# A change to a kernel

A Trainium2 kernel in Tile. Each change is traced through the code before it is run; then its result is given, and at the end why.

## The inputs

From the reference program:

~~~python
D_MODEL = 2048
BATCH = 1
SEQ = 256
DEPTH = 1
CHUNK = 64
CONV_W = 3
D_CONV = D_MODEL
N_HEADS = 16
N_KV_HEADS = 4
HEAD_DIM = 128
GROUP = N_HEADS // N_KV_HEADS
D_ATTN = N_HEADS * HEAD_DIM
D_KV = N_KV_HEADS * HEAD_DIM
IDX_HEADS = 16
IDX_DIM = 64
IDX_W_SCALE = (IDX_HEADS * IDX_DIM) ** -0.5
TOPK_MAX = 256
Q_BLOCK = 128
D_FF = 5632
ALPHA = (2.0 * DEPTH) ** 0.25
BETA = (8.0 * DEPTH) ** -0.25
LN_EPS = 1e-5
N_MOD = 6
_IN_SIZES = (D_CONV, D_CONV, D_CONV,
             D_ATTN, D_KV, D_KV,
             IDX_HEADS * IDX_DIM, IDX_DIM, IDX_HEADS,
             D_MODEL, D_MODEL)
D_IN = sum(_IN_SIZES)
kernel_name = "hybrid_shortconv_dsa_convffn_deepnorm_adaln"
_first_inputs = setup_inputs
_narrow_inputs = setup_inputs
~~~

The reference program's inputs, by name, type and shape:

~~~text
x: float32 [1, 256, 2048]
c: float32 [1, 2048]
w_cond: float32 [1, 2048, 12288]
b_cond: float32 [1, 12288]
w_in: float32 [1, 2048, 14416]
conv_a: float32 [1, 3, 2048]
idx_kn_g: float32 [1, 64]
idx_kn_b: float32 [1, 64]
w_a: float32 [1, 2048, 2048]
w_b: float32 [1, 2048, 2048]
w_o: float32 [1, 2048, 2048]
ln1_g: float32 [1, 2048]
ln1_b: float32 [1, 2048]
w_up: float32 [1, 2048, 11264]
conv_f: float32 [1, 3, 5632]
w_down: float32 [1, 5632, 2048]
ln2_g: float32 [1, 2048]
ln2_b: float32 [1, 2048]
~~~

## The kernel

This version passes the check below. Lines that stand in the diff are not repeated here, as marked.

~~~python
from contextlib import ExitStack
import numpy as np
import concourse.bass as bass
import concourse.tile as tile
from concourse import mybir
from concourse._compat import with_exitstack
from concourse.masks import make_identity
F32 = mybir.dt.float32
F32R = mybir.dt.float32r
AF = mybir.ActivationFunctionType
ALU = mybir.AluOpType
AX = mybir.AxisListType
P = 128
D = 2048
S = 256
KB = D // P
NT = S // P
G4 = 4
DFF = 5632
NFF = DFF // P
FF1 = 24
HEADS, KVH, HD = 16, 4, 128
IH, IDIM = 16, 64
TOPK = 64
CHUNK = 64
EPS = 1e-5
ALPHA = 2.0 ** 0.25
LOGIT_SCALE = HD ** -0.5
IDX_SCALE = (IH * IDIM) ** -0.5
# ... lines 30 to 37 stand in the diff
    PSUM = bass.MemoryType.PSUM
    const = ctx.enter_context(tc.tile_pool(name="const", bufs=1))
    wts = ctx.enter_context(tc.tile_pool(name="wts", bufs=1))
    acts = ctx.enter_context(tc.tile_pool(name="acts", bufs=1))
    tmp = ctx.enter_context(tc.tile_pool(name="tmp", bufs=1))
    psum = ctx.enter_context(tc.tile_pool(name="psum", bufs=1, space=PSUM))
    def row(ap, n0, n):
        return bass.AP(tensor=ap.tensor, offset=ap.offset + n0, ap=[[0, P], [1, n]])
    def act(name, dt=F32):
        return acts.tile([P, G4, S], dt, tag="act", bufs=25, name=name)
    def bank(name):
        return psum.tile([P, 512], F32, tag="mm", bufs=5, name=name)
    def abank(name):
        return psum.tile([P, 512], F32, tag="at", bufs=3, name=name)
    def raw(src, width=D):
        r = wts.tile([P, D], F32, tag="raw", bufs=4, name="raw")
        nc.sync.dma_start(r[:, :width], src)
        return r
    def unit(src, width=D):
        r = raw(src, width)
        hi = wts.tile([P, D], F32R, tag="hi", bufs=3, name="hi")
        nc.scalar.copy(hi[:, :width], r[:, :width])
        lo = wts.tile([P, D], F32R, tag="lo", bufs=3, name="lo")
        nc.vector.tensor_sub(lo[:, :width], r[:, :width], hi[:, :width].bitcast(F32))
        return hi, lo
    def split(hi, lo, x):
        nc.scalar.copy(hi, x)
        nc.vector.tensor_sub(lo, x, hi.bitcast(F32))
    class Split:
        def __init__(self, name, n=KB):
            self.name, self.hi, self.lo, self.n = name, [], [], n
        def parts(self, b):
            g, i = divmod(b, G4)
            if g == len(self.hi):
# ... lines 72 to 113 stand in the diff
    def cond(p, k):
        r = raw(t["w_cond"][p * KB + k])
        nc.vector.scalar_tensor_tensor(
            r, r, 1.0, c_b, op0=ALU.mult, op1=ALU.mult, accum_out=mod[:, p, k:k + 1])
        one = 0.0 if p in (0, 3) else 1.0
        nc.vector.tensor_scalar(
            mod[:, p, k:k + 1], mod[:, p, k:k + 1], bcond[:, p, k:k + 1], one,
            op0=ALU.add, op1=ALU.add)
    later = [(p, k) for p in (2, 3, 4, 5) for k in range(KB)]
    credit = [0.0]
    def background(rate):
        credit[0] += rate
        while credit[0] >= 1.0 and later:
# ... lines 127 to 231 stand in the diff
            per = 512 // nk
            lg = act("lg").rearrange("p a b -> p (a b)")[:, :4 * nk].rearrange("p (a b) -> p a b", a=4)
            for h0 in range(0, 4, per):
                ps = abank("lg")
                for i in range(per):
                    nc.tensor.matmul(
                        ps[:, i * nk:(i + 1) * nk], q[g][:, h0 + i, n * P:(n + 1) * P],
                        kT[:, g, :nk], start=True, stop=True)
                nc.vector.scalar_tensor_tensor(
                    lg[:, h0:h0 + per, :], ps.rearrange("p (a b) -> p a b", a=per), LOGIT_SCALE,
                    off[n][:, None, :].to_broadcast([P, per, nk]), op0=ALU.mult, op1=ALU.add)
            mx = tmp.tile([P, 4], F32, tag="mx", bufs=2, name="mx")
            nc.vector.tensor_reduce(mx, lg, axis=AX.X, op=ALU.max, negate=True)
            sm = tmp.tile([P, 4], F32, tag="sm", bufs=2, name="sm")
            for i in range(4):
                nc.scalar.activation(lg[:, i, :], lg[:, i, :], AF.Exp, bias=mx[:, i:i + 1],
                                     accum_out=sm[:, i:i + 1])
            nc.vector.reciprocal(sm, sm)
            for i in range(4):
                nc.vector.tensor_scalar_mul(lg[:, i, :], lg[:, i, :], sm[:, i:i + 1])
            po = abank("o")
            for k in range(n + 1):
                ps = abank("pT")
                for i in range(4):
                    nc.tensor.transpose(ps[:, i * P:(i + 1) * P], lg[:, i, k * P:(k + 1) * P], ident)
                pT = tmp.tile([P, 512], F32, tag="rl", bufs=3, name="pT")
                nc.scalar.copy(pT, ps)
# ... lines 259 to 362 stand in the diff
        nc.sync.dma_start(gr[:, 1, :], row(t["ln1_b"], c * 512, 512))
# ... lines 364 to 395 stand in the diff
                else:
# ... lines 397 to 410 stand in the diff
def _rows(w):
# ... lines 412 to 429 stand in the diff
        "w_b": _columns(a["w_b"][0]),
        "w_o": _rows(a["w_o"][0]),
        "ln1_cols": np.stack([a["ln1_g"][0], a["ln1_b"][0]]).reshape(2, KB, P).transpose(2, 0, 1),
        "ln1_g": a["ln1_g"][0],
        "ln1_b": a["ln1_b"][0],
        "w_up": _columns(a["w_up"][0]),
        "conv_f": a["conv_f"][0].reshape(3, NFF, P).transpose(2, 1, 0),
        "w_down": _rows(a["w_down"][0]),
        "ln2_g": a["ln2_g"][0],
        "ln2_b": a["ln2_b"][0],
    }
def build(shapes):
    import concourse.bacc as bacc
# ... lines 443 to 449 stand in the diff
    from concourse.bass_utils import run_bass_kernel_spmd
    arrays = {n: np.ascontiguousarray(v) for n, v in _layout({k: np.asarray(v) for k, v in inputs.items()}).items()}
    nc = build({n: v.shape for n, v in arrays.items()})
    r = run_bass_kernel_spmd(nc, [{f"in_{n}": v for n, v in arrays.items()}], core_ids=[0])
    return r.results[0]["out"].reshape(1, S, D)
~~~

## The check

Each version is built for the chip and then run in the instruction-level simulator with its race detector on. The run must end, and the outputs must be finite and agree with the reference within bounds. A version can fail by a data race, a semaphore race, a deadlock, NaN or inf, wrong values, a read of memory that it has not written, or a refusal by the build. The simulator fills memory that was never written with NaN and refuses most reads of bytes that still belong to an earlier tile. Tile gives a tile its slot at its first write; tiles of one tag take their slots in the order in which the code first writes them, while other ready work may be reordered; a deadlock over slots is found when the kernel is built. The race detector takes semaphore waits and drains, with what follows from them, as order. Queue order serves between TensorE's matmuls and transposes, except in the row-tile case below; on another engine it does not order a compute instruction's write after an earlier compute instruction's read, whatever the distance. It also counts as data races, when nothing orders them, two engines on one PSUM bank and 32-partition quadrant, reads included; two matmuls from different row tiles of one tiling mode into one bank and quadrant; and two Pool instructions in which different Q7 cores both read or both write the same 16 partitions, the cores being counted from each operand's start partition. A wait on an engine's compute instruction covers its earlier compute instructions. Most reads of SBUF or PSUM bytes last written under another tensor's name are refused, padding included.

## Change 1, to the kernel above

~~~diff
--- before.py
+++ after.py
@@ -30,8 +30,13 @@
 NEG = -3.0e38
 TAKEN = -3.3e38
 OFF = -1.0e37
+POOL1, POOL3, AH2, AH3, L3, L4 = 0,0,8,16,0,0
+PACE = 1,1,1,1,0
+NA = 8
+NSEG = 16
+SEGS = ((0, 2, 0, NA, 512), (2, 4, 0, NA, 512), (0, 4, NA, 16, 512), (4, 9, 0, 16, 256), (9, 16, 0, 16, 256))
 C_B, C_C, C_H, C_Q, C_K, C_V, C_QI, C_KI, C_GA, C_GB = (
-    0, 2048, 4096, 6144, 8192, 8704, 9216, 10240, 10240, 12288)
+    0, 2048, 4096, 6144, 8192, 8704, 9216, 10240, 10320, 12368)
 @with_exitstack
 def hybrid_block(ctx: ExitStack, tc: tile.TileContext, t, out):
     nc = tc.nc
@@ -72,42 +77,44 @@
                 self.hi.append(act(f"{self.name}h{g}", F32R))
                 self.lo.append(act(f"{self.name}l{g}", F32R))
             return self.hi[g][:, i, :], self.lo[g][:, i, :]
-    def wstat(ps, w, x, m=P):
-        hi, lo = w
+    def wstat(pss, ws, x, m=P):
         for k in range(KB):
             xh, xl = x.parts(k)
-            wh, wl = hi[:, k * m:(k + 1) * m], lo[:, k * m:(k + 1) * m]
-            nc.tensor.matmul(ps, wh, xh, start=k == 0, stop=False)
-            nc.tensor.matmul(ps, wh, xl, start=False, stop=False)
-            nc.tensor.matmul(ps, wl, xh, start=False, stop=k == KB - 1)
-    def xstat(ps, w, x, b0, first, last):
-        hi, lo = w
-        for i in range(G4):
-            xh, xl = x.parts(b0 + i)
-            wh, wl = hi[:, i * 512:(i + 1) * 512], lo[:, i * 512:(i + 1) * 512]
-            a, z = first and i == 0, last and i == G4 - 1
-            for n in range(NT):
-                s = slice(n * P, (n + 1) * P)
-                nc.tensor.matmul(ps[n], xh[:, s], wh, start=a, stop=False)
-                nc.tensor.matmul(ps[n], xh[:, s], wl, start=False, stop=False)
-                nc.tensor.matmul(ps[n], xl[:, s], wh, start=False, stop=z)
+            for ps, (hi, lo) in zip(pss, ws):
+                wh, wl = hi[:, k * m:(k + 1) * m], lo[:, k * m:(k + 1) * m]
+                nc.tensor.matmul(ps, wh, xh, start=k == 0, stop=False)
+                nc.tensor.matmul(ps, wh, xl, start=False, stop=False)
+                nc.tensor.matmul(ps, wl, xh, start=False, stop=k == KB - 1)
+    def xstat(ps, ws, x, b0, first, last):
+        for n in range(NT):
+            s = slice(n * P, (n + 1) * P)
+            for j, (hi, lo) in enumerate(ws):
+                for i in range(G4):
+                    xh, xl = x.parts(b0 + j * G4 + i)
+                    wh, wl = hi[:, i * 512:(i + 1) * 512], lo[:, i * 512:(i + 1) * 512]
+                    a = first and j == 0 and i == 0
+                    z = last and j == len(ws) - 1 and i == G4 - 1
+                    nc.tensor.matmul(ps[n], xh[:, s], wh, start=a, stop=False)
+                    nc.tensor.matmul(ps[n], xh[:, s], wl, start=False, stop=False)
+                    nc.tensor.matmul(ps[n], xl[:, s], wh, start=False, stop=z)
+    def groups(n, last):
+        return [(g, 1) for g in range(n)] if not last else [(g, 1) for g in range(n - 3)] + [(n - 3, 3)]
+    def row_of(cols, dst):
+        for g in range(4):
+            ps = abank("row")
+            for i in range(4):
+                k = 4 * g + i
+                nc.tensor.transpose(ps[:, i * P:(i + 1) * P], cols[:, k:k + 1].to_broadcast([P, P]), ident)
+            nc.scalar.copy(dst[g], ps)
+    c_col = const.tile([P, KB], F32)
+    nc.sync.dma_start(c_col, t["c"])
+    nc.scalar.activation(c_col, c_col, AF.Silu)
+    ident = const.tile([P, P], F32)
+    make_identity(nc, ident)
     c_b = tmp.tile([P, D], F32, tag="row", name="c_b")
-    nc.sync.dma_start(c_b, row(t["c"], 0, D))
-    nc.scalar.activation(c_b, c_b, AF.Silu)
+    row_of(c_col, [c_b[:, g * 512:(g + 1) * 512] for g in range(4)])
     bcond = const.tile([P, 6, KB], F32)
     nc.sync.dma_start(bcond, t["b_cond"])
-    ident = const.tile([P, P], F32)
-    make_identity(nc, ident)
-    conv_a = const.tile([P, KB, 3], F32)
-    nc.sync.dma_start(conv_a, t["conv_a"])
-    conv_f = const.tile([P, NFF, 3], F32)
-    nc.sync.dma_start(conv_f, t["conv_f"])
-    ln1 = const.tile([P, 2, KB], F32)
-    nc.sync.dma_start(ln1, t["ln1_cols"])
-    idx_gb = const.tile([P, 2, 2], F32)
-    nc.vector.memset(idx_gb, 0.0)
-    for j in range(2):
-        nc.sync.dma_start(idx_gb[64 * j:64 * j + 64, j, :], t["idx_gb"])
     mhalf = const.tile([P, 1], F32)
     nc.vector.memset(mhalf, -0.5)
     mod = const.tile([P, 6, KB], F32)
@@ -127,105 +134,189 @@
             credit[0] -= 1.0
             cond(*later.pop(0))
     u = Split("u")
-    for g in range(KB // G4):
-        xt = act(f"xt{g}")
-        nc.sync.dma_start(xt, t["x_t"][g])
-        for i in range(G4):
-            k = g * G4 + i
-            cond(0, k)
-            cond(1, k)
-            nc.vector.tensor_scalar(
-                xt[:, i, :], xt[:, i, :], mod[:, 1, k:k + 1], mod[:, 0, k:k + 1],
-                op0=ALU.mult, op1=ALU.add)
-            split(*u.parts(k), xt[:, i, :])
+    xt = {}
+    def modulated(k):
+        g, i = divmod(k, G4)
+        cond(0, k)
+        cond(1, k)
+        if i == 0:
+            xt[g] = act(f"xt{g}")
+            nc.sync.dma_start(xt[g], t["x_t"][g])
+        x, (hi, lo) = xt[g][:, i, :], u.parts(k)
+        nc.scalar.activation(x, x, AF.Identity, scale=mod[:, 1, k:k + 1], bias=mod[:, 0, k:k + 1])
+        nc.scalar.copy(hi, x)
+        nc.gpsimd.tensor_sub(lo, x, hi.bitcast(F32))
     def proj(c0, name):
         ps = bank(name)
-        wstat(ps[:, :S], unit(t["w_in"][c0]), u)
+        wstat([ps[:, :S]], [unit(t["w_in"][c0])], u)
         return ps
-    kw = tmp.tile([P, S], F32, tag="t1k", bufs=4, name="kw")
-    ps = bank("kw")
-    wstat(ps[:80, :S], unit(t["w_ki"], KB * 80), u, 80)
-    nc.scalar.copy(kw[:80], ps[:80, :S])
-    qi = [act(f"qi{g}") for g in range(2)]
-    for j in range(8):
-        ps = proj((C_QI) // P + j, "qi")
-        nc.scalar.copy(qi[j // 4][:, j % 4, :], ps[:, :S])
-    kT = act("kT")
-    for j in range(KVH):
-        ps = proj(C_K // P + j, "k")
-        nc.scalar.copy(kT[:, j, :], ps[:, :S])
-    q = []
-    for j in range(HEADS):
-        if j % G4 == 0:
-            q.append(act(f"q{j}"))
-        ps = proj(C_Q // P + j, "q")
-        nc.scalar.copy(q[-1][:, j % 4, :], ps[:, :S])
-        if j == 7:
-            vt = acts.tile([P, NT, 512], F32, tag="act", bufs=25, name="v")
-            pv = [bank("v0"), bank("v1")]
-            for g in range(4):
-                xstat(pv, unit(t["w_v"][g]), u, g * G4, g == 0, g == 3)
-            for n in range(NT):
-                nc.scalar.copy(vt[:, n, :], pv[n])
-    zz = tmp.tile([P, 2, P], F32, tag="t1k", bufs=4, name="zz")
-    nc.vector.memset(zz, 0.0)
-    kiT = tmp.tile([P, 2, S], F32, tag="kiT", name="kiT")
-    wi = tmp.tile([P, NT, IH], F32, tag="wi", name="wi")
+    qi, kT, q = [act(f"qi{g}") for g in range(2)], act("kT"), [act(f"q{g}") for g in range(4)]
+    vt = acts.tile([P, NT, 512], F32, tag="act", bufs=25, name="v")
+    cc, ch = [act(f"cc{g}") for g in range(4)], [act(f"ch{g}") for g in range(4)]
+    dst = qi + [kT, vt] + q + cc + ch
+    assert len(dst) == NSEG
+    def flat(x):
+        return x.rearrange("p a b -> p (a b)")
+    def seg_blocks(ps, w, k, i, n, c, first, last):
+        hi, lo = w
+        xh, xl = u.parts(k)
+        a = slice(i * n + c * P, i * n + (c + 1) * P)
+        nc.tensor.matmul(ps, hi[:, a], xh, start=first, stop=False, skip_group_check=True)
+        nc.tensor.matmul(ps, hi[:, a], xl, start=False, stop=False, skip_group_check=True)
+        nc.tensor.matmul(ps, lo[:, a], xh, start=False, stop=last, skip_group_check=True)
+    def seg_tokens(ps, w, k0, k1, n):
+        hi, lo = w
+        for m in range(NT):
+            s = slice(m * P, (m + 1) * P)
+            for k in range(k0, k1):
+                xh, xl = u.parts(k)
+                a = slice((k - k0) * n, (k - k0 + 1) * n)
+                nc.tensor.matmul(ps[m], xh[:, s], hi[:, a], start=k == k0, stop=False)
+                nc.tensor.matmul(ps[m], xh[:, s], lo[:, a], start=False, stop=False)
+                nc.tensor.matmul(ps[m], xl[:, s], hi[:, a], start=False, stop=k == k1 - 1)
+    done = [0]
+    def ahead(k):
+        while done[0] < k:
+            modulated(done[0])
+            done[0] += 1
+    def seg_unit(sg, j, w, ps):
+        k0, k1, u0, _, n = SEGS[sg]
+        if dst[u0 + j * n // 512] is vt:
+            f = [ps[0], ps[1]] if n == 512 else [ps[0][:, :256], ps[0][:, 256:]]
+            seg_tokens(f, w, k0, k1, n)
+            return
+        for c in range(n // P):
+            for k in range(k0, k1):
+                seg_blocks(ps[c // 2][:, c % 2 * S:(c % 2 + 1) * S], w, k, k - k0, n, c, k == k0, k == k1 - 1)
+    def seg_end(sg, j, ps):
+        k0, _, u0, _, n = SEGS[sg]
+        x = dst[u0 + j * n // 512]
+        for h, p in enumerate(ps):
+            if n == 256 and x is vt:
+                y, p = x[:, :, j % 2 * 256:(j % 2 + 1) * 256], p.rearrange("p (a b) -> p a b", a=2)
+            else:
+                b = h if n == 512 else j % 2
+                y = flat(x)[:, b * 512:(b + 1) * 512]
+            if k0 == 0:
+                nc.scalar.copy(y, p)
+            elif sg == 1 and (j + h) % 2 < POOL1 or sg == 3 and j % 4 < POOL3:
+                z = tmp.tile([P, 512], F32, tag="rl", bufs=3, name="part")
+                nc.scalar.copy(z, ps[h])
+                nc.gpsimd.tensor_add(y, y, z.rearrange("p (a b) -> p a b", a=2) if x is vt and n == 256 else z)
+            else:
+                nc.vector.tensor_add(y, y, p)
+    def segment(sg, to, each=None, lead=0):
+        k0, k1, u0, u1, n = SEGS[sg]
+        num = (u1 - u0) * 512 // n
+        start = max(done[0], k1)
+        if lead:
+            ws, pss = [], [[bank("s") for _ in range(n // 256)] for _ in range(lead)]
+            for k in range(k0, k1):
+                ahead(k + 1)
+                if k - k0 < lead:
+                    ws.append(unit(t[f"w_s{sg}"][k - k0], (k1 - k0) * n))
+                for j in range(lead):
+                    if j < len(ws):
+                        for kk in range(k0 if j == k - k0 else k, k + 1):
+                            for c in range(n // P):
+                                seg_blocks(pss[j][c // 2][:, c % 2 * S:(c % 2 + 1) * S], ws[j], kk, kk - k0, n, c,
+                                           kk == k0 and c % 2 == 0, kk == k1 - 1)
+        ahead(k1)
+        for j in range(num):
+            if j < lead:
+                ps = pss[j]
+            else:
+                w = unit(t[f"w_s{sg}"][j], (k1 - k0) * n)
+                ps = [bank("s") for _ in range(n // 256)]
+                seg_unit(sg, j, w, ps)
+            seg_end(sg, j, ps)
+            ahead(start + min(to - start, (to - start) * (j + 1 + PACE[sg]) // num))
+            if each:
+                each(j)
+    segment(0, 4, lead=2)
+    segment(1, 5)
+    segment(2, AH2)
+    conv_a = const.tile([P, KB, 3], F32)
+    nc.sync.dma_start(conv_a, t["conv_a"])
+    conv_f = const.tile([P, NFF, 3], F32)
+    nc.sync.dma_start(conv_f, t["conv_f"])
+    ln1 = const.tile([P, 2, KB], F32)
+    nc.sync.dma_start(ln1, t["ln1_cols"])
+    idx_gb = const.tile([P, 2, 2], F32)
+    nc.vector.memset(idx_gb, 0.0)
+    for j in range(2):
+        nc.sync.dma_start(idx_gb[64 * j:64 * j + 64, j, :], t["idx_gb"])
+    def conv3(dst, x, w):
+        nc.scalar.activation(dst, x[:, 0:S], AF.Copy, scale=w[:, 0:1])
+        for j in (1, 2):
+            nc.vector.scalar_tensor_tensor(
+                dst, x[:, j:j + S], w[:, j:j + 1], dst, op0=ALU.mult, op1=ALU.add)
+    def padded():
+        x = tmp.tile([P, S + 2], F32, tag="pad", bufs=2, name="pad")
+        nc.gpsimd.memset(x[:, 0:2], 0.0)
+        return x
+    def t1k(name):
+        return tmp.tile([P, S], F32, tag="t1k", bufs=4, name=name)
+    off = []
     def rstd(dst, var):
         nc.vector.tensor_scalar_add(dst, var, EPS)
         nc.gpsimd.tensor_tensor(dst, dst, mhalf, op=ALU.pow)
-    for n in range(NT):
-        s = slice(n * P, (n + 1) * P)
-        ps = abank("kwT")
-        nc.tensor.transpose(ps[:, :80], kw[:80, s], ident[:80, :80])
-        nc.scalar.activation(wi[:, n, :], ps[:, 64:80], AF.Copy, scale=IDX_SCALE)
-        st = tmp.tile([P, 6], F32, tag="st6", bufs=2, name="st")
-        mv = tmp.tile([P, 2], F32, tag="mv", bufs=2, name="mv")
-        rs = tmp.tile([P, 1], F32, tag="rs", bufs=2, name="rs")
-        nc.vector.bn_stats(st, ps[:, :64])
-        nc.vector.bn_aggr(mv, st)
-        rstd(rs, mv[:, 1:2])
-        for j in range(2):
-            nc.vector.tensor_scalar(
-                zz[:, j, 64 * j:64 * j + 64], ps[:, :64], mv[:, 0:1], rs,
-                op0=ALU.subtract, op1=ALU.mult)
-        pz = abank("kiT")
-        for j in range(2):
-            nc.tensor.transpose(pz[:, j * P:(j + 1) * P], zz[:, j, :], ident)
-            nc.vector.tensor_scalar(
-                kiT[:, j, s], pz[:, j * P:(j + 1) * P], idx_gb[:, j, 0:1], idx_gb[:, j, 1:2],
-                op0=ALU.mult, op1=ALU.add)
-    off = []
-    for n in range(NT):
-        nk = (n + 1) * P
-        per = 512 // nk
-        sc = tmp.tile([P, S], F32, tag="sc", bufs=2, name="sc")[:, :nk]
-        for h0 in range(0, IH, per):
-            ps = abank("dots")
-            for i in range(per):
-                h = h0 + i
-                nc.tensor.matmul(
-                    ps[:, i * nk:(i + 1) * nk], qi[h // 8][:, h // 2 % 4, n * P:(n + 1) * P],
-                    kiT[:, h % 2, :nk], start=True, stop=True)
-            rl = tmp.tile([P, 512], F32, tag="rl", bufs=3, name="rl")
-            nc.scalar.activation(rl, ps, AF.Relu)
-            for i in range(per):
-                h = h0 + i
-                r = rl[:, i * nk:(i + 1) * nk]
-                if h == 0:
-                    nc.vector.tensor_scalar_mul(sc, r, wi[:, n, 0:1])
-                else:
-                    nc.vector.scalar_tensor_tensor(
-                        sc, r, wi[:, n, h:h + 1], sc, op0=ALU.mult, op1=ALU.add)
-        nc.vector.memset(sc[:CHUNK, nk - CHUNK:], NEG)
-        m8 = tmp.tile([P, 8], F32, tag="m8", bufs=2, name="m8")
-        for _ in range(TOPK // 8):
-            nc.vector.max(m8, sc)
-            nc.vector.match_replace(sc, m8, sc, TAKEN)
-        nc.vector.tensor_scalar(sc, sc, TAKEN, OFF, op0=ALU.not_equal, op1=ALU.mult)
-        off.append(sc)
+    def indexer():
+        zz = tmp.tile([P, 2, P], F32, tag="t1k", bufs=4, name="zz")
+        nc.vector.memset(zz, 0.0)
+        kiT = tmp.tile([P, 2, S], F32, tag="kiT", name="kiT")
+        wi = tmp.tile([P, NT, IH], F32, tag="wi", name="wi")
+        for n in range(NT):
+            s = slice(n * P, (n + 1) * P)
+            ps = abank("kwT")
+            nc.tensor.transpose(ps[:, :80], kw[:80, s], ident[:80, :80])
+            nc.scalar.activation(wi[:, n, :], ps[:, 64:80], AF.Copy, scale=IDX_SCALE)
+            st = tmp.tile([P, 6], F32, tag="st6", bufs=2, name="st")
+            mv = tmp.tile([P, 2], F32, tag="mv", bufs=2, name="mv")
+            rs = tmp.tile([P, 1], F32, tag="rs", bufs=2, name="rs")
+            nc.vector.bn_stats(st, ps[:, :64])
+            nc.vector.bn_aggr(mv, st)
+            rstd(rs, mv[:, 1:2])
+            for j in range(2):
+                nc.vector.tensor_scalar(
+                    zz[:, j, 64 * j:64 * j + 64], ps[:, :64], mv[:, 0:1], rs,
+                    op0=ALU.subtract, op1=ALU.mult)
+            pz = abank("kiT")
+            for j in range(2):
+                nc.tensor.transpose(pz[:, j * P:(j + 1) * P], zz[:, j, :], ident)
+                nc.vector.tensor_scalar(
+                    kiT[:, j, s], pz[:, j * P:(j + 1) * P], idx_gb[:, j, 0:1], idx_gb[:, j, 1:2],
+                    op0=ALU.mult, op1=ALU.add)
+        for n in range(NT):
+            nk = (n + 1) * P
+            per = 512 // nk
+            sc = tmp.tile([P, S], F32, tag="sc", bufs=2, name="sc")[:, :nk]
+            for h0 in range(0, IH, per):
+                ps = abank("dots")
+                for i in range(per):
+                    h = h0 + i
+                    nc.tensor.matmul(
+                        ps[:, i * nk:(i + 1) * nk], qi[h // 8][:, h // 2 % 4, n * P:(n + 1) * P],
+                        kiT[:, h % 2, :nk], start=True, stop=True)
+                rl = tmp.tile([P, 512], F32, tag="rl", bufs=3, name="rl")
+                nc.scalar.activation(rl, ps, AF.Relu)
+                for i in range(per):
+                    h = h0 + i
+                    r = rl[:, i * nk:(i + 1) * nk]
+                    if h == 0:
+                        nc.vector.tensor_scalar_mul(sc, r, wi[:, n, 0:1])
+                    else:
+                        nc.vector.scalar_tensor_tensor(
+                            sc, r, wi[:, n, h:h + 1], sc, op0=ALU.mult, op1=ALU.add)
+            nc.vector.memset(sc[:CHUNK, nk - CHUNK:], NEG)
+            m8 = tmp.tile([P, 8], F32, tag="m8", bufs=2, name="m8")
+            for _ in range(TOPK // 8):
+                nc.vector.max(m8, sc)
+                nc.vector.match_replace(sc, m8, sc, TAKEN)
+            nc.vector.tensor_scalar(sc, sc, TAKEN, OFF, op0=ALU.not_equal, op1=ALU.mult)
+            off.append(sc)
     o = []
-    for g in range(KVH):
+    def attend(g):
         og = act(f"o{g}")
         for n in range(NT):
             nk = (n + 1) * P
@@ -259,104 +350,116 @@
                 nc.tensor.matmul(po, vt[:, k, g * P:(g + 1) * P], pT, start=k == 0, stop=k == n)
             nc.scalar.copy(og[:, :, n * P:(n + 1) * P], po.rearrange("p (a b) -> p a b", a=4))
         o.append(og)
-    def conv3(dst, x, w):
-        nc.scalar.activation(dst, x[:, 0:S], AF.Copy, scale=w[:, 0:1])
-        for j in (1, 2):
-            nc.vector.scalar_tensor_tensor(
-                dst, x[:, j:j + S], w[:, j:j + 1], dst, op0=ALU.mult, op1=ALU.add)
-    def padded():
-        x = tmp.tile([P, S + 2], F32, tag="pad", bufs=2, name="pad")
-        nc.gpsimd.memset(x[:, 0:2], 0.0)
-        return x
-    def t1k(name):
-        return tmp.tile([P, S], F32, tag="t1k", bufs=4, name=name)
+    segment(3, AH3, lead=L3)
+    kw = tmp.tile([P, S], F32, tag="t1k", bufs=4, name="kw")
+    ps = bank("kw")
+    wstat([ps[:80, :S]], [unit(t["w_ki"], KB * 80)], u, 80)
+    nc.scalar.copy(kw[:80], ps[:80, :S])
+    def meanwhile(j):
+        background(0.25)
+        if j == 7:
+            indexer()
+        if j in (11, 13, 15, 17):
+            attend((j - 11) // 2)
+        if j >= 24:
+            for b in (2 * (j - 24), 2 * (j - 24) + 1):
+                x = padded()
+                y = cc[b // 4][:, b % 4, :]
+                nc.vector.tensor_mul(x[:, 2:], y, ch[b // 4][:, b % 4, :])
+                conv3(y, x, conv_a[:, b, :])
+    segment(4, 16, meanwhile, lead=L4)
     ya = Split("ya")
     for j in range(KB):
-        pc = proj(C_C // P + j, "cc")
-        cc = t1k("cc")
-        nc.scalar.copy(cc, pc[:, :S])
-        ph = proj(C_H // P + j, "ch")
-        x = padded()
-        nc.vector.tensor_mul(x[:, 2:], cc, ph[:, :S])
-        y = t1k("y")
-        conv3(y, x, conv_a[:, j, :])
-        pb = proj(C_B // P + j, "cb")
+        y = cc[j // 4][:, j % 4, :]
+        pb = proj(j, "cb")
         nc.vector.tensor_mul(y, y, pb[:, :S])
         split(*ya.parts(j), y)
-        background(1.1)
+        background(0.75)
     ma = [act(f"ma{g}") for g in range(KB // G4)]
     for j in range(KB):
-        pg = proj(C_GA // P + j, "ga")
+        pg = proj(KB + j, "ga")
         sg = t1k("sg")
         nc.scalar.activation(sg, pg[:, :S], AF.Sigmoid)
+        background(0.42)
         pa = bank("a")
-        wstat(pa[:, :S], unit(t["w_a"][j]), ya)
+        wstat([pa[:, :S]], [unit(t["w_a"][j])], ya)
         nc.vector.tensor_mul(ma[j // 4][:, j % 4, :], sg, pa[:, :S])
-        background(1.1)
+        background(0.42)
     yb = Split("yb")
     for k in range(KB):
         split(*yb.parts(k), o[k // 4][:, k % 4, :])
     mg = Split("mg")
     for j in range(KB):
-        pg = proj(C_GB // P + j, "gb")
+        pg = proj(2 * KB + j, "gb")
         sg = t1k("sg")
         nc.scalar.activation(sg, pg[:, :S], AF.Sigmoid)
+        background(0.42)
         pb = bank("b")
-        wstat(pb[:, :S], unit(t["w_b"][j]), yb)
+        wstat([pb[:, :S]], [unit(t["w_b"][j])], yb)
         m = t1k("m")
         nc.vector.tensor_mul(m, sg, pb[:, :S])
         nc.vector.tensor_add(m, m, ma[j // 4][:, j % 4, :])
         split(*mg.parts(j), m)
-        background(2.0)
-    def row_of(p):
-        r = tmp.tile([P, D], F32, tag="row", name=f"row{p}")
-        for g in range(4):
-            ps = abank("row")
-            for i in range(4):
-                k = 4 * g + i
-                nc.tensor.transpose(ps[:, i * P:(i + 1) * P],
-                                    mod[:, p, k:k + 1].to_broadcast([P, P]), ident)
-            nc.scalar.copy(r[:, g * 512:(g + 1) * 512], ps)
-        return r
-    gm = row_of(2)
+        background(0.42)
+    gm = [flat(x)[:, h * 512:(h + 1) * 512] for x in (act("gm"), act("gm")) for h in range(2)]
+    row_of(mod[:, 2, :], gm)
     v = []
+    ab = const.tile([P, 2, KB], F32)
+    nc.vector.tensor_mul(ab[:, 0, :], ln1[:, 0, :], mod[:, 4, :])
+    nc.vector.tensor_mul(ab[:, 1, :], ln1[:, 1, :], mod[:, 4, :])
+    nc.vector.tensor_add(ab[:, 1, :], ab[:, 1, :], mod[:, 3, :])
+    u2 = Split("u2")
     st = tmp.tile([P, NT, 4, 6], F32, tag="stats", bufs=1, name="st1")
+    def moments(st, n):
+        mv = tmp.tile([P, 2], F32, tag="mv", bufs=2, name="mv")
+        rs = tmp.tile([P, 1], F32, tag="rs", bufs=2, name="rs")
+        nc.vector.bn_aggr(mv, st[:, n].rearrange("p a b -> p (a b)"))
+        rstd(rs, mv[:, 1:2])
+        off = tmp.tile([P, 1], F32, tag="nmr", bufs=2, name="nmr")
+        nc.vector.scalar_tensor_tensor(off, mv[:, 0:1], -1.0, rs, op0=ALU.mult, op1=ALU.mult)
+        return mv[:, 0:1], rs, off
+    def modulated2(n):
+        s = slice(n * P, (n + 1) * P)
+        _, rs, off = moments(st, n)
+        for g in range(KB // G4):
+            y = v[g][:, n, :]
+            nc.scalar.activation(y, y, AF.Identity, scale=rs, bias=off)
+            ps = abank("zT")
+            x = tmp.tile([P, G4, P], F32, tag="rl", bufs=3, name="u2")
+            for i in range(G4):
+                nc.tensor.transpose(ps[:, i * P:(i + 1) * P], y[:, i * P:(i + 1) * P], ident)
+            for i in range(G4):
+                k = g * G4 + i
+                if i < 3:
+                    nc.vector.tensor_scalar(
+                        x[:, i, :], ps[:, i * P:(i + 1) * P], ab[:, 0, k:k + 1], ab[:, 1, k:k + 1],
+                        op0=ALU.mult, op1=ALU.add)
+                else:
+                    nc.scalar.activation(x[:, i, :], ps[:, i * P:(i + 1) * P], AF.Identity,
+                                         scale=ab[:, 0, k:k + 1], bias=ab[:, 1, k:k + 1])
+            u2.parts(g * G4)
+            hi, lo = u2.hi[g][:, :, s], u2.lo[g][:, :, s]
+            nc.scalar.copy(hi, x)
+            eng = nc.gpsimd if n == 0 else nc.vector
+            last = eng.tensor_sub(lo, x, hi.bitcast(F32))
+        return last
     for c in range(4):
         vc = acts.tile([P, NT, 512], F32, tag="act", bufs=25, name=f"v{c}")
         xr = acts.tile([P, NT, 512], F32, tag="act", bufs=25, name=f"xr{c}")
         nc.sync.dma_start(xr, t["x"][:, :, c * 512:(c + 1) * 512])
         pm = [bank("m0"), bank("m1")]
-        for g in range(4):
-            xstat(pm, unit(t["w_o"][c * 4 + g]), mg, g * G4, g == 0, g == 3)
+        for g, m in groups(4, c == 3):
+            xstat(pm, [unit(t["w_o"][c * 4 + g + i]) for i in range(m)], mg, g * G4, g == 0, g + m == 4)
+            if c < 3:
+                background(0.6)
+        v.append(vc)
         for n in range(NT):
-            nc.vector.tensor_mul(vc[:, n, :], gm[:, c * 512:(c + 1) * 512], pm[n])
-            nc.vector.scalar_tensor_tensor(
-                vc[:, n, :], xr[:, n, :], ALPHA, vc[:, n, :], op0=ALU.mult, op1=ALU.add)
-            nc.vector.bn_stats(st[:, n, c, :], vc[:, n, :])
-        v.append(vc)
-    def norm(st, v, n):
-        mv = tmp.tile([P, 2], F32, tag="mv", bufs=2, name="mv")
-        rs = tmp.tile([P, 1], F32, tag="rs", bufs=2, name="rs")
-        nc.vector.bn_aggr(mv, st[:, n].rearrange("p a b -> p (a b)"))
-        rstd(rs, mv[:, 1:2])
-        for c in range(4):
-            nc.vector.tensor_scalar(v[c][:, n, :], v[c][:, n, :], mv[:, 0:1], rs,
-                                    op0=ALU.subtract, op1=ALU.mult)
-    for n in range(NT):
-        norm(st, v, n)
-    ab = const.tile([P, 2, KB], F32)
-    nc.vector.tensor_mul(ab[:, 0, :], ln1[:, 0, :], mod[:, 4, :])
-    nc.vector.tensor_mul(ab[:, 1, :], ln1[:, 1, :], mod[:, 4, :])
-    nc.vector.tensor_add(ab[:, 1, :], ab[:, 1, :], mod[:, 3, :])
-    u2 = Split("u2")
-    for k in range(KB):
-        ps = abank("zT")
-        for n in range(NT):
-            nc.tensor.transpose(ps[:, n * P:(n + 1) * P], v[k // 4][:, n, (k % 4) * P:(k % 4 + 1) * P], ident)
-        x = t1k("u2")
-        nc.vector.tensor_scalar(x, ps[:, :S], ab[:, 0, k:k + 1], ab[:, 1, k:k + 1],
-                                op0=ALU.mult, op1=ALU.add)
-        split(*u2.parts(k), x)
+            y = vc[:, n, :]
+            nc.vector.tensor_mul(y, gm[c], pm[n])
+            nc.vector.scalar_tensor_tensor(y, xr[:, n, :], ALPHA, y, op0=ALU.mult, op1=ALU.add)
+            nc.vector.bn_stats(st[:, n, c, :], y)
+            if c == 3:
+                last = modulated2(n)
     for c in range(4):
         gr = acts.tile([P, 2, 512], F32, tag="act", bufs=25, name="lnrow")
         nc.sync.dma_start(gr[:, 0, :], row(t["ln1_g"], c * 512, 512))
@@ -364,32 +467,46 @@
         for n in range(NT):
             nc.gpsimd.tensor_mul(v[c][:, n, :], v[c][:, n, :], gr[:, 0, :])
             nc.gpsimd.tensor_add(v[c][:, n, :], v[c][:, n, :], gr[:, 1, :])
-    gf = row_of(5)
     st2 = tmp.tile([P, NT, 4, 6], F32, tag="stats", bufs=1, name="st2")
     for half, (f0, f1) in enumerate(((0, FF1), (FF1, NFF))):
         h = Split(f"h{half}", f1 - f0)
         for f in range(f0, f1):
-            pa = bank("ha")
-            wstat(pa[:, :S], unit(t["w_up"][f]), u2)
+            pa, pg = bank("ha"), bank("hg")
+            if f == 0:
+                wstat([pa[:, :S], pg[:, :S]], [unit(t["w_up"][f]), unit(t["w_up"][NFF + f])], u2)
+            else:
+                wstat([pa[:, :S]], [unit(t["w_up"][f])], u2)
             x = padded()
             nc.scalar.copy(x[:, 2:], pa[:, :S])
             y = t1k("hy")
             conv3(y, x, conv_f[:, f, :])
             nc.scalar.activation(y, y, AF.Gelu_apprx_tanh)
-            pg = bank("hg")
-            wstat(pg[:, :S], unit(t["w_up"][NFF + f]), u2)
+            if f > 0:
+                wstat([pg[:, :S]], [unit(t["w_up"][NFF + f])], u2)
             nc.vector.tensor_mul(y, y, pg[:, :S])
             split(*h.parts(f - f0), y)
+            with tc.issue_after(last.ins):
+                background(0.75)
+        if half == 0:
+            assert not later
+            gf = tmp.tile([P, D], F32, tag="row", name="gf")
+            gf = [gf[:, g * 512:(g + 1) * 512] for g in range(4)]
+            row_of(mod[:, 5, :], gf)
+        if half == 1:
+            ln2 = []
+            for c in range(4):
+                ln2.append(acts.tile([P, 2, 512], F32, tag="act", bufs=25, name="ln2"))
+                nc.sync.dma_start(ln2[c][:, 0, :], row(t["ln2_g"], c * 512, 512))
+                nc.sync.dma_start(ln2[c][:, 1, :], row(t["ln2_b"], c * 512, 512))
         ng = (f1 - f0) // G4
         for c in range(4):
-            cs = slice(c * 512, (c + 1) * 512)
             pm = [bank("y0"), bank("y1")]
-            for g in range(ng):
-                xstat(pm, unit(t["w_down"][c * (NFF // G4) + f0 // G4 + g]), h, g * G4,
-                      g == 0, g == ng - 1)
+            for g, m in groups(ng, half == 1 and c == 3):
+                ws = [unit(t["w_down"][c * (NFF // G4) + f0 // G4 + g + i]) for i in range(m)]
+                xstat(pm, ws, h, g * G4, g == 0, g + m == ng)
             for n in range(NT):
                 y = tmp.tile([P, 512], F32, tag="rl", bufs=3, name="yd")
-                nc.vector.tensor_mul(y, gf[:, cs], pm[n])
+                nc.vector.tensor_mul(y, gf[c], pm[n])
                 if half == 0:
                     nc.vector.scalar_tensor_tensor(
                         v[c][:, n, :], v[c][:, n, :], ALPHA, y, op0=ALU.mult, op1=ALU.add)
@@ -397,14 +514,17 @@
                     nc.vector.tensor_add(v[c][:, n, :], v[c][:, n, :], y)
                     nc.vector.bn_stats(st2[:, n, c, :], v[c][:, n, :])
     for n in range(NT):
-        norm(st2, v, n)
+        mean, rs, off = moments(st2, n)
         for c in range(4):
-            gr = acts.tile([P, 2, 512], F32, tag="act", bufs=25, name="lnrow2")
-            nc.sync.dma_start(gr[:, 0, :], row(t["ln2_g"], c * 512, 512))
-            nc.sync.dma_start(gr[:, 1, :], row(t["ln2_b"], c * 512, 512))
-            nc.vector.tensor_mul(v[c][:, n, :], v[c][:, n, :], gr[:, 0, :])
-            nc.vector.tensor_add(v[c][:, n, :], v[c][:, n, :], gr[:, 1, :])
-            nc.sync.dma_start(out[n * P:(n + 1) * P, c * 512:(c + 1) * 512], v[c][:, n, :])
+            y = v[c][:, n, :]
+            if c < 2 - n:
+                nc.scalar.activation(y, y, AF.Identity, scale=rs, bias=off)
+                nc.gpsimd.tensor_mul(y, y, ln2[c][:, 0, :])
+                nc.gpsimd.tensor_add(y, y, ln2[c][:, 1, :])
+            else:
+                nc.vector.scalar_tensor_tensor(y, y, mean, ln2[c][:, 0, :], op0=ALU.subtract, op1=ALU.mult)
+                nc.vector.scalar_tensor_tensor(y, y, rs, ln2[c][:, 1, :], op0=ALU.mult, op1=ALU.add)
+            nc.sync.dma_start(out[n * P:(n + 1) * P, c * 512:(c + 1) * 512], y)
 def _columns(w):
     k, n = w.shape
     return np.ascontiguousarray(w.reshape(k // P, P, n // P, P).transpose(2, 1, 0, 3)).reshape(n // P, P, k)
@@ -412,18 +532,23 @@
     k, n = w.shape
     w = w.reshape(k // 512, 4, P, n // 512, 512).transpose(3, 0, 2, 1, 4)
     return np.ascontiguousarray(w).reshape(n // 512 * (k // 512), P, 2048)
+def _segment(w, k0, k1, u0, u1, n):
+    w = w[k0 * P:k1 * P, u0 * 512:u1 * 512].reshape(k1 - k0, P, -1, n).transpose(2, 1, 0, 3)
+    return np.ascontiguousarray(w).reshape(w.shape[0], P, (k1 - k0) * n)
 def _layout(a):
     x, w_in = a["x"][0], a["w_in"][0]
-    blocks = np.concatenate([w_in[:, :C_KI], w_in[:, C_KI + 80:]], 1)
+    whole = np.concatenate([w_in[:, :C_C], w_in[:, C_GA:]], 1)
+    seg = np.concatenate([w_in[:, a:b] for a, b in (
+        (C_QI, C_KI), (C_K, C_V), (C_V, C_QI), (C_Q, C_K), (C_C, C_Q))], 1)
     return {
         "x": x.reshape(NT, P, D).transpose(1, 0, 2),
         "x_t": x.T.reshape(KB // G4, G4, P, S).transpose(0, 2, 1, 3),
-        "c": a["c"].reshape(D),
+        "c": a["c"].reshape(KB, P).T,
         "w_cond": a["w_cond"][0].T.reshape(6 * KB, P, D),
         "b_cond": a["b_cond"][0].reshape(6, KB, P).transpose(2, 0, 1),
-        "w_in": _columns(blocks),
+        "w_in": _columns(whole),
         "w_ki": w_in[:, C_KI:C_KI + 80].reshape(KB, P, 80).transpose(1, 0, 2).reshape(P, KB * 80),
-        "w_v": _rows(w_in[:, C_V:C_QI]),
+        **{f"w_s{i}": _segment(seg, *g) for i, g in enumerate(SEGS)},
         "conv_a": a["conv_a"][0].reshape(3, KB, P).transpose(2, 1, 0),
         "idx_gb": np.stack([a["idx_kn_g"][0], a["idx_kn_b"][0]], 1),
         "w_a": _columns(a["w_a"][0]),
@@ -443,7 +568,7 @@
     nc = bacc.Bacc("TRN2", target_bir_lowering=False, num_devices=1)
     t = {n: nc.dram_tensor(f"in_{n}", list(s), F32, kind="ExternalInput").ap() for n, s in shapes.items()}
     out = nc.dram_tensor("out", [S, D], F32, kind="ExternalOutput").ap()
-    with tile.TileContext(nc) as tc:
+    with tile.TileContext(nc, schedule_with_timeline_sim=True) as tc:
         hybrid_block(tc, t, out)
     return nc
 def kernel(**inputs):
~~~

### Trace

1. Hunks in order.
 - Constants: SEGS, lead counts, and C_GA/C_GB moved to 10320/12368.
 - `wstat` and `xstat` take lists; `row_of` is generic; `c_col` is new.
 - x modulation becomes lazy (`modulated`, `ahead`), with Pool writing `lo`.
 - q, k, v, qi, cc and ch are built by five segments into 16 "act" tiles, using "mm" banks.
 - The indexer and attention run inside segment 4.
 - The `background` rates change; `gm` moves to "act"; `ab` is computed before the w_o loop.
 - `modulated2` replaces `norm` plus the transposes.
 - The FFN gains `issue_after` and background calls, the ln2 rows are preloaded, the tail is rewritten, and the layouts follow.

2. Does SBUF still fit?
 - act 25·4096 = 102400; raw, hi and lo 10·8192 = 81920; together 184320.
 - tmp: row 8192, t1k 4096, pad 2112, rl 6144, sc 2048, kiT 2048, wi 128, stats 192, and seven small two-slot tags including `nmr` at 64 each (448). That is 25408.
 - const: 512+384+192+544+128+32+32+384+128 plus c_col 64 = 2400.
 - The total is 212128 against about 208 KiB, the usable size the Trainium skill gives on its SBUF page. It fits by about 700 bytes. PSUM is 5+3 = 8 banks.

3. Segment shapes.
 - Widths (k1-k0)·n are 1024, 1024, 2048, 1280 and 1792, all within D.
 - Segment 0, unit j=3 is `vt`: ps[m] holds 512 columns, and `flat(x)[:, h*512:...]` matches token block h.
 - At n=256, middle unit j=7 is `vt` second half: `x[:, :, 256:512]` against a (2, 256) view of the bank. Last unit j=31 is dst[15], half 1.
 - K ranges cover 0–2, 2–4, 4–9, 9–16 for the first eight tiles and 0–4, 4–9, 9–16 for the rest. Every block is counted once.
 - `_layout` concatenates qi 1024, k 512, v 512, q 2048, C and H 4096, which is the order of `dst`.

4. Can a start flag destroy a partial sum?
 - With lead, start is `kk == k0 and c % 2 == 0`. Block c=0 clears the bank's bits and block c=1 overwrites on clear bits, then both add. The Trainium skill's PSUM page gives exactly this idiom for disjoint columns.
 - k=0 feeds j=0 only; k=1 feeds j=0 with kk=1 and j=1 with kk=0,1. None is missed.
 - Without lead, block c=1 starts only after c=0 has finished its k loop, and same-bank TensorE work keeps queue order. Clearing bits leaves data in place, so the sums survive.

5. Do the 25 "act" slots deadlock?
 - u takes 8 and dst 16, leaving one for xt. At xt3: six u tiles, 16 dst, xt2 and xt3 make 24. The two u tiles for group 3 then need xt2's slot, whose readers are earlier Activation and Pool work. No cycle.
 - In `attend(0)` at j=11, the qi tiles are free after `indexer()` at j=7: u 8, kT, vt, q 4, cc 4, ch 4 = 22, plus lg and o0. q0 is complete at j=9.
 - ya: 8+4+4+8 = 24. mg group 3: u 8, ma 1, yb 8, mg 8 = 25. h0: u2 8, v 4, h 12, lnrow 1 = 25. Each count fits.
 - The three-unit `groups` tail needs three hi and three lo slots, which exist.

6. Operand checks. Pool's new `tensor_sub`, `tensor_add` and `tensor_mul` have SBUF operands only; `z` is copied out of PSUM before any Pool add, and POOL1 and POOL3 are 0 anyway. `vector.tensor_add(y, y, p)` has one PSUM input. `Identity` with [P,1] scale and bias fits ScalarE's affine form. `c_b` is fully written by four copies before `cond` reads it.

7. Is each `mod` column written before its new reader? `later` lists p=2,3,4,5 with 16 k each, 64 items; items 0–15 are p=2, 16–31 p=3, 32–47 p=4. `modulated` covers p=0 and 1. Credit by program position:
 - `meanwhile`: `background(0.25)` for 32 units, total 8.
 - ya loop: 16 · 0.75 = 12, total 20.
 - ma loop: two calls of 0.42 for 16 trips, 13.44, total 33.44.
 - mg loop: two calls of 0.42 for 16 trips, 13.44, total 46.88.

 `while credit[0] >= 1.0` has therefore popped 46 items, 0 to 45. The last is (4, 13).

8. What reads next? `row_of(mod[:, 2, :], gm)` needs items 0–15: done. Then, still before `for c in range(4)`, comes `nc.vector.tensor_mul(ab[:, 0, :], ln1[:, 0, :], mod[:, 4, :])`, which reads all 16 columns of p=4. Columns 14 and 15 are items 46 and 47, not yet issued. The `mod[:, 3, :]` read needs items up to 31: done.

9. Could anything else write mod[:, 4, 14:16] earlier?
 - `mod = const.tile([P, 6, KB], F32)` is followed directly by `def cond`, with no memset.
 - The only writers are the `accum_out=mod[:, p, k:k + 1]` of `cond` and its in-place tensor_scalar.
 - The next call is `background(0.6)` in the w_o loop: credit goes 0.88 to 1.48 and pops item 46, after the `ab` reads in program order. Tile records that write as following the read, so reordering cannot supply the value.
 - The passing code had 16·1.1·2 + 16·2.0 = 67.2 before `ab`, so all 64 were done; the lower rates remove that.

10. Consequence. `mod` has its own bufs=1 slot, so these columns hold no earlier tile's bytes: they are never-written memory, filled with NaN. Both multiplies read them; if such a read were let through, `ab[:, :, 14:16]` would become NaN, then u2 blocks 14 and 15, and through `wstat` every FFN column.

11. Remaining places. `assert not later` holds: 46.88 + 7.2 + 24·0.75 = 72.08 exceeds 64, so the build does not stop there. `gf` takes the "row" slot after the last `cond` reader of `c_b`. In the tail, `mean, rs, off = moments(st2, n)` rebinds the name `off`, but only after every `attend` call has read the list `off`.

12. Forecast. Build, slots and segments look sound. The certain fault on every schedule is the read of `mod[:, 4, 14:16]` by the `ab` multiplies before any write. It should fail as a read of never-written memory; NaN is the form in which the same fault would spread if it were noticed only later.

Verdict before the run: it reads memory that it has not written, or goes out of bounds (chance of passing: 4 in 100).

### Result

The version read memory that it had not written, or went out of bounds.

~~~text
RuntimeError: Attempt to read data for sbuf tensor mod_107 (id: 11) accessed memory that's partially uninitialized
~~~

## Trying a fix

Steps 7 to 9 found this fault. The message's `mod_107` is `mod`; its unwritten part is `mod[:, 4, 14:16]`, since 46.88 credits pop 46 items and the `ab` reads need 48. The cure moves those reads to c=2, when 54.08 credits have popped 54.

~~~diff
--- before.py
+++ after.py
@@ -406,7 +406,4 @@
     v = []
     ab = const.tile([P, 2, KB], F32)
-    nc.vector.tensor_mul(ab[:, 0, :], ln1[:, 0, :], mod[:, 4, :])
-    nc.vector.tensor_mul(ab[:, 1, :], ln1[:, 1, :], mod[:, 4, :])
-    nc.vector.tensor_add(ab[:, 1, :], ab[:, 1, :], mod[:, 3, :])
     u2 = Split("u2")
     st = tmp.tile([P, NT, 4, 6], F32, tag="stats", bufs=1, name="st1")
@@ -454,4 +451,8 @@
                 background(0.6)
         v.append(vc)
+        if c == 2:
+            nc.vector.tensor_mul(ab[:, 0, :], ln1[:, 0, :], mod[:, 4, :])
+            nc.vector.tensor_mul(ab[:, 1, :], ln1[:, 1, :], mod[:, 4, :])
+            nc.vector.tensor_add(ab[:, 1, :], ab[:, 1, :], mod[:, 3, :])
         for n in range(NT):
             y = vc[:, n, :]
~~~

All 16 columns of p=4 are issued before the moved reads, and `modulated2` first uses `ab` at c=3. The rates, tile counts and space total stay the same, and `mod[:, 5, :]` is guarded by `assert not later`. The remaining risk is a fault in the attention, FFN or tail code that the early stop hid; the trace found none, so a pass is likely. Chance of passing: 87 in 100.

The patched version passed the check.

The run confirms the patch in the check's simulator; the patched version was not run on a chip. It cures the fault: all 16 columns of p=4 are computed before the moved `ab` reads. It gives up only the early place of the `ab` lines and keeps the rates. The bound still rests on the credit total. A higher rate in the `ya` loop would be another place to mend; a check beside the reads would mend nothing, but it would stop the build if the total fell short again.

## Why change 1 failed

The deciding rule is the check's: most reads of bytes never written are refused, those of the `ab` multiplies included. Program order fixes which write a read can depend on, so a `cond` issued after the `ab` multiplies cannot supply their columns.

Before the change, the same lines were protected by rates that emptied the queue: 17.6 + 17.6 + 32 = 67.2, above 64. The change lowered the rates and also moved the `ab` lines from after the `w_o` loop to before it. Placed behind that loop's new `background(0.6)` calls but before `modulated2` at c=3, they would have had 54.08 credits, enough for the 48 items they need.

A chip would be harmed too: by the code, two columns of `ab` would come from leftover SBUF bytes and corrupt u2 blocks 14 and 15.

The trace in hindsight. The forecast was right, by the real cause. Steps 7 to 9 decided it, and recounted they hold, as do the 72.08 of step 11, the 212128-byte total of step 2 and the 25-tile counts of step 5. The trace named no second fault. The first result settles that the build accepts the changed version, and that the simulator stops at the unwritten read rather than reporting NaN later. It did not test what follows the `ab` multiplies. The patched version ran that part as well and passed, so no second fault was hidden there under this check.

To carry over. When a change retunes the rates of work drained by a credit counter, or moves a reader of that work, sum the credits up to each reader and compare the items popped with the last column it reads. A check that the queue is empty later in the program does not cover an earlier reader.
